# Hybrid layer: gated recurrence branch, indexed sparse attention branch, merge, normalisation

A Trainium2 kernel in raw Bass, and a series of changes to it. Each change is traced through the code, then its result is given.

The PE runs projections in units of up to 256 weight columns, each product split into high and low parts, and the main loops on the compute engines follow one step counter `q` with four steps per unit. Side work hangs on steps: index scores and attention up to about step 68, and from step 64 on, for the recurrent branch, two pairs `p` of decay preparation (`Q_PREP`), near and far factors (`Q_NEAR`) and a tree of twelve products (`Q_TREE`, `TREE`, `TREE_AT`). Tree products alternate between two PSUM banks, `log_bank[idx % 2]`; the PE signals `log_full`, and ACT or DVE empties the bank and signals `log_out`. The buffers `dec`, `k_c`, `q_c`, `far`, `far_f`, `k_l` and `q_r` are reused between levels and pairs, and only counted semaphores such as `qk_done`, `far_done`, `proj_out` and `lo_dve` order the engines.

## The inputs

The reference program's inputs, by name, type and shape:

~~~text
x: float32 [1, 512, 1024]
w_in: float32 [1, 1024, 6728]
b_in: float32 [1, 6728]
w_up_a: float32 [1, 512, 1024]
w_up_b: float32 [1, 512, 1024]
w_out: float32 [1, 1024, 1024]
lb_logits: float32 [1, 512]
norm_a_g: float32 [1, 512]
rel_bias: float32 [32, 8]
ln_g: float32 [1, 1024]
ln_b: float32 [1, 1024]
~~~

## The kernel

This version passes the check below. Parts that the changes do not touch are left out, as marked.

~~~python
from contextlib import ExitStack
import numpy as np
import concourse.bass as bass
from concourse import mybir
F32 = mybir.dt.float32
F32R = mybir.dt.float32r
I32 = mybir.dt.int32
ALU = mybir.AluOpType
ACT = mybir.ActivationFunctionType
P = 128
D_MODEL, SEQ, DEPTH = 1024, 512, 1
D_A = D_B = 512
HEADS_A, HEADS_B, HEADS_I = 4, 8, 8
TOPK = min(256, SEQ // 4)
BUCKETS, MAX_DISTANCE = 32, 128
ALPHA = (2 * DEPTH) ** 0.25
LN_EPS, RMS_EPS = 1e-5, 1e-6
KT = D_MODEL // P
TB = SEQ // P
UW = 256
QSCALE = 64 ** -0.5
WSCALE = HEADS_I ** -0.5
NEG = -1e30
TAKEN = -3e38
F_FLOOR = -40.0
SEG = 64
NSEG = SEQ // SEG
LEVELS = (64, 32, 16, 8, 4, 2, 1)
UNITS = ["kiwi", "qi0", "qi1", "zb0", "zb1", "za0", "za1", "qb0", "kb0", "vb0", "qb1", "kb1", "vb1",
         "ia0", "ia1", "fa0", "fa1", "qa0", "qa1", "ga0", "ga1", "ga2", "ga3",
         "gb0", "gb1", "up0", "gb2", "up1", "gb3", "up2", "up3"]
NMAIN = len(UNITS)
NOUT = 4
NU = NMAIN + NOUT
COLUMNS = {"qa": 0, "fa": 512, "ia": 1024, "za": 1536, "qb": 2048, "kb": 2560, "vb": 3072, "zb": 3584,
           "qi": 4096, "ki": 4608, "wi": 4672, "ga": 4680, "gb": 5704}
WKI = 64 + HEADS_I
NPROJ = [sum(n != "kiwi" and not n.startswith("up") for n in UNITS[:u]) for u in range(NMAIN + 1)]
DOTS = [(b, h) for b in range(1, TB) for h in range(HEADS_I)]
ITEMS = [(b, 4 * g + h) for g in range(2) for b in range(TB) for h in range(4)]
GROUPS = [(g, b) for g in range(2) for b in range(TB)]
QK0 = len(DOTS)
TREE0 = QK0 + len(ITEMS)
N_CONSTS = 6
T5W = 3 * P
TREE = [("diag", 0), ("diag", 1), ("lv", 0), ("lv", 1), ("lv", 2), ("128", 0),
        ("lv", 3), ("256", 0), ("lv", 4), ("256", 1), ("lv", 5), ("lv", 6)]
NTREE = len(TREE)
Q_DOTS = 4 * 3
Q_ITEM = [39 + 2 * (i // 2) if i < 16 else 55 + 4 * ((i - 16) // 2) // 3 for i in range(len(ITEMS))]
Q_GROUP = [Q_ITEM[4 * n + 3] + 4 for n in range(len(GROUPS))]
Q_PREP = (64, 68)
Q_NEAR = (72, 78)
Q_TREE = (73, 82)
TREE_AT = (0, 0, 1, 1, 2, 3, 3, 4, 4, 5, 5, 6)
Q_MERGE = Q_TREE[1] + 10
LO_DVE = (0, 1) + tuple(range(Q_PREP[0] // 4 + 1, Q_MERGE // 4 + 2))
ROUNDS = TOPK // 8
DMA_SCRATCH, CONST_BYTES, ALIGNED = 4096, 128, 6144
FAR_COPIES = [sum(b >= 2 and h % 4 < 2 for b, h in ITEMS[:i + 1]) for i in range(len(ITEMS))]
def topk_rounds():
    plan = {}
    for b, first, per in ((1, 18, 1.8), (2, 27, 1.8), (3, 36, 1.8)):
        for r in range(ROUNDS):
            plan.setdefault(first + int(r / per), []).append((b, r))
    return plan
def hybrid_kernel(nc, x_t, x_tok, w_units, w_kiwi, b_cols, b_ia, b_vb, lb_cols, g_cols, rel_bias,
                  ln_g, ln_b, one_hot, ident, causal, tree_masks, out):
    with ExitStack() as ctx:
        def sb(name, shape, dt=F32, stack=ctx):
            return stack.enter_context(nc.sbuf_tensor(name, shape, dt))
        def sem(name):
            return ctx.enter_context(nc.semaphore(name))
# ... lines 74 to 150 left out
        ps = [ctx.enter_context(nc.psum_tensor(f"bank{i}", [P, 512], F32)) for i in range(8)]
# ... lines 152 to 155 left out
        t5_row = nc.dram_tensor("t5_row", [HEADS_B, T5W], F32).ap()
# ... lines 157 to 173 left out
        proj_out = [sem(f"proj_out{j}") for j in range(2)]
        log_full, log_out = sem("log_full"), [sem(f"log_out{j}") for j in range(2)]
        turn_full, turn_out = sem("turn_full"), [sem(f"turn_out{j}") for j in range(2)]
        pv_done, recur_done = sem("pv_done"), sem("recur_done")
        out_out = [sem(f"out_out{j}") for j in range(2)]
        up_out = [sem(f"up_out{j}") for j in range(4)]
        w_idx_done, relu_used, pen_done = sem("w_idx_done"), sem("relu_used"), sem("pen_done")
        logit_pre, exp_done, rcp_done, norm_done = (sem(n) for n in ("logit_pre", "exp_done", "rcp_done", "norm_done"))
        z_sig, gate_a_done = sem("z_sig"), sem("gate_a_done")
        f_dve, f_act, cum_done, k_done = (sem(n) for n in ("forget_dve", "forget_act", "cum_done", "k_done"))
        seg_decay, rl_done, near_done = sem("seg_decay"), sem("rl_done"), sem("near_done")
        reset_set, far_done = sem("reset_set"), sem("far_done")
        dist_end, dist_done = sem("dist_end"), sem("dist_done")
        fac_done, qk_done = sem("fac_done"), sem("qk_done")
        sq_done, rms_done, branch_a = (sem(n) for n in ("sq_done", "rms_done", "branch_a"))
        o_hi_done, o_lo_done = sem("o_hi_done"), sem("o_lo_done")
        mix_done, m_hi_done, m_lo_done = (sem(n) for n in ("mix_done", "m_hi_done", "m_lo_done"))
        y_full, y_aggr = sem("y_full"), sem("y_aggr")
        ln_log, ln_rstd, y_done = sem("ln_log"), sem("ln_rstd"), sem("y_done")
        rounds = topk_rounds()
        def unit_width(u):
            return WKI if u < NMAIN and UNITS[u] == "kiwi" else UW
        def raw(u):
            return kiwi_raw if u == 0 else w_raw[:, u % 2, :].rearrange("p (k n) -> p k n", k=KT)
        def split_target(u, kiwi, over_x, ring):
# ... lines 199 to 203 left out
            return ring[:, u % 2, :, :]
        def wait_split_target(eng, u):
            gb3, up2, up3 = (UNITS.index(n) for n in ("gb3", "up2", "up3"))
            last = {NMAIN: gb3, NMAIN + 1: gb3, NMAIN + 2: up2, NMAIN + 3: up3}.get(u, u - 2)
            if last >= 1:
                eng.wait_ge(part_done, parts(last, 1))
        def parts(u, i):
            return 2 * u + i if u else 1
        def wait_lo(eng, u, n):
            if u in LO_DVE:
                eng.wait_ge(lo_dve, 4 * LO_DVE.index(u) + n)
            else:
                eng.wait_ge(lo_done, 4 * (u - sum(d < u for d in LO_DVE)) + n)
        def wait_proj_out(eng, name, i):
            eng.wait_ge(proj_out[i], NPROJ[UNITS.index(name)] + 1)
        def wait_log_out(eng, idx):
            eng.wait_ge(log_out[idx % 2], idx // 2 + 1)
        def wait_turn_out(eng, idx):
            eng.wait_ge(turn_out[idx % 2], idx // 2 + 1)
        def wait_tree_out(eng, p):
            wait_log_out(eng, TREE0 + NTREE * (p + 1) - 2)
            wait_log_out(eng, TREE0 + NTREE * (p + 1) - 1)
        def wait_lvl_multiplied(eng, p, lv):
            eng.wait_ge(log_full, TREE0 + NTREE * p + TREE.index(("lv", lv)) + 1)
        def items_at(q):
            return [i for i in range(len(ITEMS)) if Q_ITEM[i] == q]
        def groups_at(q):
            return [n for n in range(len(GROUPS)) if Q_GROUP[n] == q]
        def rows(h):
            return slice(64 * (h % 2), 64 * (h % 2) + 64)
        def queries(b):
            return slice(b * P, b * P + P)
        def tree_at(q):
            return [(p, n) for p in range(2) for n in range(NTREE) if Q_TREE[p] + TREE_AT[n] == q]
        def flat(ap):
            return ap.rearrange("p a t -> p (a t)")
        def groups(tile, h):
            return tile.rearrange("p (n w) -> p n w", w=2 * h)
        def strided(base, dims):
            return bass.AP(base.tensor, base.offset, [list(base.ap[0])] + dims)
        def forget_tiles(p):
            return (dec_1, log_1) if p else (dec, k_c)
        def att_blocks(a, h=None):
            step = SEQ + P
            if h is None:
                return strided(att[:, a, 0, 0:P], [[step, TB], [1, P]])
            return strided(att[:, a, 0, h:P], [[step, TB], [2 * h, 64 // h], [1, h]])
        def z_part(n):
            return (z_b if n < 4 else z_a)[:, n % 4, :]
        def wait_dist(eng, p, lv):
            eng.wait_ge(dist_done, 6 * p + lv)
        def part_out_at(q):
            u, i = (q // 4 - 1, 1) if q % 4 == 0 else (q // 4, 0)
            if u < 0 or q % 2 or not UNITS[u][2:].isdigit():
                return None
            return UNITS[u][:2], 2 * int(UNITS[u][2]) + i
        def merged_at(q):
            part = part_out_at(q)
            return part[1] if part and part[0] == "up" else None
        def level_distance(engine, p, lv):
            h = LEVELS[lv]
            c = groups(flat(cum[:, 2 * p:2 * p + 2, :]), h)
            return engine.tensor_tensor(groups(dec[:, lv % 2, :], h), c,
                                        c[:, :, h - 1:h].broadcast_to([P, 2 * SEQ // (2 * h), 2 * h]), ALU.subtract)
        block = ctx.enter_context(nc.Block())
        @block.sync
        def _(sp):
            def load_half(u, a):
                c = slice(a * KT // 2 * UW, (a + 1) * KT // 2 * UW)
                sp.dma_start(w_raw[:, u % 2, c], w_units[u - 1][:, c]).then_inc(w_in[u % 2][a], 16)
# ... lines 274 to 304 left out
        def _(pe):
            def split_product(dst, a_hi, a_lo, b_hi, b_lo, first, last):
                nc.tensor.matmul(dst, a_hi, b_hi, start=first, stop=False)
                nc.tensor.matmul(dst, a_hi, b_lo, start=False, stop=False)
                return nc.tensor.matmul(dst, a_lo, b_hi, start=False, stop=last)
            def wait_piece(u, k):
                if k % 2 == 0:
                    wait_lo(pe, u, k // 2 + 1)
                if u == 0:
                    pe.wait_ge(x_lo_done, k + 1)
            def wait_bank(u, i):
                if NPROJ[u]:
                    pe.wait_ge(proj_out[i], NPROJ[u])
# ... lines 318 to 329 left out
                def kiwi(k):
                    wait_piece(0, k)
                    return split_product(kiwi_bank[0:WKI, :], kiwi_hi[:, k, :], kiwi_lo[:, k, :],
                                         x_hi[:, k, :], x_lo[:, k, :], k == 0, k == KT - 1)
# ... lines 334 to 390 left out
            def log_slot(idx):
                if idx >= 2:
                    wait_log_out(pe, idx - 2)
                return log_bank[idx % 2]
# ... lines 395 to 406 left out
            def scores(i):
                b, h = ITEMS[i]
                dst = log_slot(QK0 + i)
                if b == 0 and h % 2 == 0:
                    wait_proj_out(pe, f"qb{h // 4}", h // 2 % 2)
                    wait_proj_out(pe, f"kb{h // 4}", h // 2 % 2)
# ... lines 413 to 423 left out
            def attend(i):
# ... lines 425 to 427 left out
                wait_turn_out(pe, i + 1)
                if b == 0 and h % 4 == 0:
                    wait_proj_out(pe, f"vb{h // 4}", 0)
                    wait_proj_out(pe, f"vb{h // 4}", 1)
                if h % 4 == 0 and n >= 2:
                    pe.wait_ge(out_out[n % 2], n // 2)
                for c in range(b + 1):
                    for e in range(2):
                        mm = nc.tensor.matmul(out_bank[n % 2][rows(e), queries(h % 4 // 2)],
                                              v_b[:, c, (h + e) * 64:(h + e) * 64 + 64],
                                              prob_t[:, (i + e) % 4, queries(c)], start=(c == 0), stop=(c == b),
                                              skip_group_check=True)
                        if c == b:
                            mm.then_inc(pv_done, 1)
            def tree(p, n):
                kind, m = TREE[n]
                idx = TREE0 + NTREE * p + n
                dst = log_slot(idx)
                if kind == "diag":
                    pe.wait_ge(k_done, 2 * (p + 1))
                    wait_proj_out(pe, f"qa{p}", m)
                    for t in range(TB):
                        mm = nc.tensor.matmul(dst[:, queries(t)], k_a[:, 2 * p + m, queries(t)],
                                              q_a[:, 2 * p + m, queries(t)], start=True, stop=True)
                elif kind == "lv":
                    if m == 0:
                        pe.wait_ge(near_done, 2 * p + 2)
                    else:
                        pe.wait_ge(qk_done, 2 * (6 * p + m))
                    for a in range(2):
                        for t in range(TB):
                            c = (a * TB + t) * 64
                            if m == 0:
                                parts = ((k_l[:, a, t * P:t * P + 64], q_r[:, a, t * P + 64:t * P + P], 0, 0),)
                            else:
                                key = k_c[:, (m - 1) % 2, a * SEQ + t * P:a * SEQ + t * P + P]
# ... lines 464 to 468 left out
                            for keys, later, row, col in parts:
                                mm = nc.tensor.matmul(dst[row:row + keys.shape[-1], c + col:c + col + later.shape[-1]],
                                                      keys, later, start=True, stop=True)
                elif kind == "128":
                    pe.wait_ge(far_done, 6 * p + 4)
                    for a in range(2):
                        for t in range(2):
                            mm = nc.tensor.matmul(dst[:, queries(2 * a + t)], far[:, 0, a, queries(t)],
                                                  far[:, 1, a, queries(t)], start=True, stop=True)
                else:
                    pe.wait_ge(far_done, 6 * p + 6)
                    for t in range(2):
                        mm = nc.tensor.matmul(dst[:, t * 256:t * 256 + 256], far[:, 2, m, queries(t)],
# ... lines 482 to 500 left out
            def side(q):
                if q == 8:
                    turn_wi()
                for i in range(2 * (q - Q_DOTS), 2 * (q - Q_DOTS) + 2):
                    if 0 <= i < len(DOTS):
                        dots(i)
                for i in items_at(q - 3)[::2]:
                    attend(i)
                for i in items_at(q - 2):
                    turn_probs(i)
                for i in items_at(q):
                    scores(i)
                for p, n in tree_at(q):
                    tree(p, n)
                for h in range(HEADS_A):
                    if q == Q_TREE[h // 2] + 8:
                        recur(h)
                    if q == Q_TREE[h // 2] + 9:
                        mean_square(h)
            def t5_table():
                pe.wait_ge(table_in, 32)
                pe.wait_ge(w_idx_done, 1)
                nc.tensor.matmul(turn_bank[0][0:HEADS_B, 0:T5W], rel_sb[:], hot_sb[:], start=True,
                                 stop=True).then_inc(table_full, 1)
# ... lines 525 to 559 left out
        def _(act):
            def round_tiles(u, k):
                nc.scalar.activation(split_target(u, kiwi_hi, x_hi, w_hi)[:, k, :], raw(u)[:, k, :],
                                     ACT.Copy).then_inc(hi_done, 1)
# ... lines 564 to 571 left out
            def round_x(k):
                act.wait_ge(x_in[k], 16)
                nc.scalar.activation(x_hi[:, k, :], x_raw[:, k, :], ACT.Copy).then_inc(x_hi_done, 1)
# ... lines 575 to 643 left out
            def forget(p, n):
                d, log_sig = forget_tiles(p)
                act.wait_ge(f_dve, 4 * p + (1, 1, 2, 2, 4)[n])
                if n in (1, 3):
                    act.wait_ge(f_act, 5 * p + (1, 0, 3)[n - 1])
                if n == 0:
                    if p == 0:
                        act.wait_ge(lb_step, 4)
                        nc.scalar.activation(lb[:, 6, :], lb[:, 5, :], ACT.Ln, bias=1.0, scale=-1.0).then_inc(lb_log, 1)
                    nc.scalar.activation(d[:, 0, :], d[:, 0, :], ACT.Exp).then_inc(f_act, 1)
                elif n == 1:
                    nc.scalar.activation(d[:, 0, :], d[:, 0, :], ACT.Ln, bias=1.0).then_inc(f_act, 1)
                elif n == 2:
                    nc.scalar.activation(d[:, 1, :], d[:, 1, :], ACT.Exp, scale=-1.0).then_inc(f_act, 1)
                elif n == 3:
                    act.wait_ge(lb_log, 1)
                    for a in range(2):
                        c = slice(a * SEQ, a * SEQ + SEQ)
                        nc.scalar.activation(d[:, 1, c], d[:, 1, c], ACT.Ln, bias=1.0,
                                             scale=lb[:, 5, 2 * p + a:2 * p + a + 1]).then_inc(f_act, 1)
                else:
                    for a in range(2):
                        nc.scalar.activation(k_a[:, 2 * p + a, :], log_sig[:, 1, a * SEQ:a * SEQ + SEQ], ACT.Exp,
                                             bias=lb[:, 6, 2 * p + a:2 * p + a + 1]).then_inc(k_done, 1)
            def near_factors(p):
                act.wait_ge(cum_done, 2 * (p + 1))
                cp = cum[:, 2 * p:2 * p + 2, :]
                if p:
                    wait_lvl_multiplied(act, 0, 0)
                    act.wait_ge(far_done, 6)
                else:
                    act.wait_ge(reset_set, 1)
                nc.scalar.activation(far_g[:], cp[:, :, SEG - 1::SEG], ACT.Exp).then_inc(seg_decay, 1)
                ends = cp[:, :, SEG - 1::SEG]
                for dst, src in ((far_f[:, 0, :, 0:4:2], ends[:, :, 1:8:4]), (far_f[:, 1, :, 1:4:2], ends[:, :, 2:8:4]),
                                 (far_f[:, 2, :, 2:3], ends[:, :, 3:4]), (far_f[:, 3, :, 1:2], ends[:, :, 4:5])):
                    nc.scalar.activation(dst, src, ACT.Exp).then_inc(seg_decay, 1)
                nc.scalar.activation(q_r[:], cp, ACT.Exp).then_inc(rl_done, 1)
                act.wait_ge(dist_end, p + 1)
                nc.scalar.activation(k_l[:], k_l[:], ACT.Exp).then_inc(rl_done, 1)
            def level_factors(p, lv):
                wait_dist(act, p, lv)
                h = LEVELS[lv]
                v = groups(dec[:, lv % 2, :], h)
                nc.scalar.activation(v[:, :, h:2 * h], v[:, :, h:2 * h], ACT.Exp).then_inc(fac_done, 1)
                nc.scalar.activation(v[:, :, 0:h], v[:, :, 0:h], ACT.Exp, scale=-1.0).then_inc(fac_done, 1)
            def tree_copy(p, n):
                kind, m = TREE[n]
                if kind == "diag" or (kind == "lv" and m >= 2):
                    return
                idx = TREE0 + NTREE * p + n
                act.wait_ge(log_full, idx + 1)
                bank = log_bank[idx % 2]
                if kind == "lv":
                    for d in range(2):
                        wait_log_out(act, TREE0 + NTREE * p + d)
                    h = LEVELS[m]
                    for row, col in ((0, 0),) if m == 0 else ((0, 0), (64, 32)):
                        keys = slice(row, row + h)
                        src = bank[keys, :].rearrange("p (a t n) -> p a t n", a=2, t=TB)[:, :, :, col:col + h]
                        base = att[keys, 0, 0, row + h:row + 2 * h]
                        ins = nc.scalar.activation(strided(base, [[TB * SEQ, 2], [SEQ + P, TB], [1, h]]), src, ACT.Copy)
                elif kind == "128":
                    for a in range(2):
                        ins = nc.scalar.activation(
                            strided(att[:, a, 0, P:2 * P], [[2 * (SEQ + P), 2], [1, P]]),
                            bank[:, 2 * a * P:2 * a * P + 2 * P].rearrange("p (t n) -> p t n", t=2), ACT.Copy)
                else:
                    ins = nc.scalar.activation(att[:, m, 0:2, 2 * P:SEQ],
                                               bank[:].rearrange("p (t n) -> p t n", t=2), ACT.Copy)
                ins.then_inc(log_out[idx % 2], 1)
            def squares(h):
                act.wait_ge(recur_done, h + 1)
                if h >= 2:
                    act.wait_ge(branch_a, h - 1)
                nc.scalar.activation(square[:, h % 2, :], out_bank[h % 2][:], ACT.Square).then_inc(sq_done, 1)
# ... lines 720 to 727 left out
            def round_merged(m):
                act.wait_ge(mix_done, m + 1)
                nc.scalar.activation(m_hi[:, m, :], mix[:, m % 2, :], ACT.Copy).then_inc(m_hi_done, 1)
            def side(q):
                for i in range(2 * (q - Q_DOTS), 2 * (q - Q_DOTS) + 2):
                    if 0 <= i < len(DOTS):
                        relu(i)
                for i in items_at(q):
                    softmax_exp(i)
                for i in items_at(q):
                    normalise(i)
                for p in range(2):
                    at = q - Q_PREP[p]
                    if at == 0:
                        forget(p, 0)
                        forget(p, 1)
                    if at == 1:
                        forget(p, 2)
                        forget(p, 3)
                    if at == 2:
                        forget(p, 4)
                    if q == Q_NEAR[p] - 1:
                        near_factors(p)
                for p in range(2):
                    for lv in range(max(1, q - Q_TREE[p] + 2), min(6, q - Q_TREE[p] + 2) + 1):
                        level_factors(p, lv)
                for p, n in tree_at(q):
                    tree_copy(p, n)
                for h in range(HEADS_A):
                    if q == Q_TREE[h // 2] + 8:
                        squares(h)
                    if q == Q_TREE[h // 2] + 9:
                        inverse_rms(h)
            nc.scalar.preload_act_table_set("sigmoid_and_others")
            act.dma_start(kiwi_raw[:].rearrange("p k n -> p (k n)"), w_kiwi).then_inc(kiwi_in, 16)
            act.dma_start(bias[:], b_cols).then_inc(early_in, 16)
            act.dma_start(id_sb[:], ident).then_inc(early_in, 16)
# ... lines 765 to 784 left out
            for q in range(4 * NMAIN):
                u, j = q // 4, q % 4
                if j == 0 and u >= 1:
                    leave_bank(u - 1, 1)
                elif j == 2 and u >= 1:
                    leave_bank(u, 0)
                elif q == 7:
# ... lines 792 to 829 left out
        def _(dve):
            steps = [0]
            def link(ins):
                steps[0] += 1
                ins.then_inc(dve_step, 1)
                dve.wait_ge(dve_step, steps[0])
            def split_x(k):
                dve.wait_ge(x_hi_done, k + 1)
                nc.vector.tensor_tensor(x_lo[:, k, :], x_raw[:, k, :], x_hi[:, k, :].bitcast(F32),
                                        ALU.subtract).then_inc(x_lo_done, 1)
            def lower_bound():
                nc.vector.tensor_tensor(lb[:, 1, :], lb[:, 0, :], lb[:, 0, :], ALU.subtract).then_inc(lb_step, 1)
                dve.wait_ge(lb_exp, 1)
                nc.vector.reciprocal(lb[:, 3, :], lb[:, 2, :]).then_inc(lb_step, 1)
                dve.wait_ge(lb_step, 2)
                nc.vector.tensor_tensor(lb[:, 4, :], lb[:, 2, :], lb[:, 3, :], ALU.mult).then_inc(lb_step, 1)
                dve.wait_ge(lb_step, 3)
                nc.vector.tensor_tensor(lb[:, 5, :], lb[:, 4, :], lb[:, 4, :], ALU.subtract).then_inc(lb_step, 1)
                dve.wait_ge(lb_step, 4)
            def turn_t5(h):
                dve.wait_ge(t5_in, 16)
                src = t5_turned[:, h:h + 4, 2 * P - 1:2 * P]
                nc.vector.tensor_copy(t5[:, h:h + 4, :], strided(src, [[2 * P, 4], [-1, 2 * P]])).then_inc(t5_done, 1)
            def leave_bank(u, i):
                name = UNITS[u]
                kind = name[:2]
                if name == "kiwi" and i == 0:
                    dve.wait_ge(k_hi_done, 1)
                    dve.wait_ge(wi_done, 1)
                    nc.vector.scalar_tensor_tensor(out=k_lo2[0:64, :], in0=kiwi_bank[0:64, :],
                                                   scalar=bias[0:64, 2 * u:2 * u + 1], in1=k_hi2[0:64, :].bitcast(F32),
                                                   op0=ALU.add, op1=ALU.subtract).then_inc(kiwi_out, 1)
                    dve.wait_ge(kiwi_out, 1)
                    nc.vector.tensor_copy(k_lo2[64:P, :], k_lo2[0:64, :]).then_inc(k_twice, 1)
# ... lines 864 to 954 left out
            def forget(p, n):
                f = flat(cum[:, 2 * p:2 * p + 2, :])
                d, logs = forget_tiles(p)
                log_sig = logs[:, 0, :]
                if n == 0:
                    if p:
                        dve.wait_ge(pv_done, len(ITEMS))
                    wait_proj_out(dve, f"fa{p}", 0)
                    wait_proj_out(dve, f"fa{p}", 1)
                    nc.vector.scalar_tensor_tensor(out=d[:, 0, :], in0=f, scalar=-1.0, in1=f, op0=ALU.mult,
                                                   op1=ALU.min).then_inc(f_dve, 1)
                    nc.vector.tensor_scalar(d[:, 1, :], f, F_FLOOR, None, ALU.max).then_inc(f_dve, 1)
                elif n == 1:
                    dve.wait_ge(f_act, 5 * p + 2)
                    nc.vector.scalar_tensor_tensor(out=log_sig, in0=f, scalar=0.0, in1=d[:, 0, :], op0=ALU.min,
                                                   op1=ALU.subtract).then_inc(f_dve, 1)
                    dve.wait_ge(f_dve, 4 * p + 3)
                    nc.vector.tensor_tensor(logs[:, 1, :], log_sig, f, ALU.subtract).then_inc(f_dve, 1)
                else:
                    dve.wait_ge(f_dve, 4 * p + 4)
                    dve.wait_ge(f_act, 5 * p + 5)
                    link(nc.vector.tensor_tensor(log_sig, log_sig, d[:, 1, :], ALU.add))
                    dve.wait_ge(reset_set, 3)
                    for a in range(2):
                        nc.vector.tensor_tensor_scan(cum[:, 2 * p + a, :], reset[:], log_sig[:, a * SEQ:a * SEQ + SEQ],
                                                     0.0, ALU.mult, ALU.add).then_inc(cum_done, 1)
            def near_products(p):
                dve.wait_ge(rl_done, 2 * p + 2)
                dve.wait_ge(k_done, 2 * (p + 1))
                wait_proj_out(dve, f"qa{p}", 0)
                wait_proj_out(dve, f"qa{p}", 1)
                nc.vector.tensor_tensor(q_r[:], q_r[:], q_a[:, 2 * p:2 * p + 2, :], ALU.mult).then_inc(near_done, 1)
                nc.vector.tensor_tensor(k_l[:], k_l[:], k_a[:, 2 * p:2 * p + 2, :], ALU.mult).then_inc(near_done, 1)
            def far_factors(p):
                dve.wait_ge(seg_decay, 5 * (p + 1))
                for dst, x, y in ((far_f[:, 2, :, 1:2], far_f[:, 2, :, 2:3], far_g[:, :, 2:3]),
# ... lines 991 to 993 left out
                    link(nc.vector.tensor_tensor(dst, x, y, ALU.mult))
            def far_products_128(p):
                dve.wait_ge(near_done, 2 * p + 2)
                if p:
                    dve.wait_ge(log_full, TREE0 + NTREE)
                for kind, (src, quad0) in enumerate(((k_l, 0), (q_r, 2))):
                    for a in range(2):
                        s4 = src[:, a, :].rearrange("p (b s t) -> p b s t", b=2, t=SEG)[:, :, quad0:quad0 + 2, :]
                        f4 = far_f[:, kind, a, :].rearrange("p (b s) -> p b s", b=2)
                        nc.vector.tensor_tensor(far[:, kind, a, :].rearrange("p (b s t) -> p b s t", b=2, t=SEG), s4,
                                                f4.unsqueeze(3).broadcast_to([P, 2, 2, SEG]),
                                                ALU.mult).then_inc(far_done, 1)
            def far_products_256(p):
                for kind, (src, half) in enumerate(((k_l, 0), (q_r, 256)), 2):
                    s4 = src[:, :, half:half + 256].rearrange("p a (s t) -> p a s t", t=SEG)
                    nc.vector.tensor_tensor(far[:, kind, :, :].rearrange("p a (s t) -> p a s t", t=SEG), s4,
                                            far_f[:, kind, :, :].unsqueeze(3).broadcast_to([P, 2, 4, SEG]),
                                            ALU.mult).then_inc(far_done, 1)
            def end_distance(p):
                if p:
                    dve.wait_ge(far_done, 6)
                    wait_lvl_multiplied(dve, 0, 0)
                c = flat(cum[:, 2 * p:2 * p + 2, :]).rearrange("p (s t) -> p s t", t=SEG)
                dve.wait_ge(cum_done, 2 * (p + 1))
                nc.vector.tensor_tensor(flat(k_l[:]).rearrange("p (s t) -> p s t", t=SEG),
                                        c[:, :, SEG - 1:SEG].broadcast_to([P, 2 * NSEG, SEG]), c,
                                        ALU.subtract).then_inc(dist_end, 1)
            def distance(p, lv):
                if lv > 2:
                    dve.wait_ge(qk_done, 2 * (6 * p + lv - 2))
                level_distance(nc.vector, p, lv).then_inc(dist_done, 1)
            def level_products(p, lv):
                h = LEVELS[lv]
                ring = (lv - 1) % 2
                dve.wait_ge(fac_done, 2 * (6 * p + lv))
                if lv > 2:
                    wait_lvl_multiplied(dve, p, lv - 2)
                elif p:
                    wait_lvl_multiplied(dve, 0, lv + 4)
                v = groups(dec[:, lv % 2, :], h)
                q = groups(flat(q_a[:, 2 * p:2 * p + 2, :]), h)
                k = groups(flat(k_a[:, 2 * p:2 * p + 2, :]), h)
                nc.vector.tensor_tensor(flat(q_c[:, ring]).rearrange("p (n t) -> p n t", t=h), v[:, :, h:2 * h],
                                        q[:, :, h:2 * h], ALU.mult).then_inc(qk_done, 1)
                nc.vector.tensor_tensor(groups(k_c[:, ring, :], h)[:, :, 0:h], v[:, :, 0:h], k[:, :, 0:h],
                                        ALU.mult).then_inc(qk_done, 1)
            def tree_place(p, n):
                kind, m = TREE[n]
                if kind in ("128", "256") or (kind == "lv" and m < 2):
                    return
                idx = TREE0 + NTREE * p + n
                bank = log_bank[idx % 2]
                dve.wait_ge(log_full, idx + 1)
                if kind == "diag":
                    if p:
                        dve.wait_ge(recur_done, m + 1)
                    else:
                        dve.wait_ge(k_done, 4)
                    nc.vector.tensor_tensor(att_blocks(m), bank[:].rearrange("p (t n) -> p t n", t=TB),
                                            id_sb[:].unsqueeze(1).broadcast_to([P, TB, P]),
                                            ALU.mult).then_inc(log_out[idx % 2], 1)
                    return
                h = LEVELS[m]
                link_level(p, m)
                for a in range(2):
                    src = strided(bank[:, a * 256:a * 256 + 256], [[64, TB], [h, 64 // h], [1, h]])
                    mask = strided(masks_sb[:, m - 2, :], [[0, TB], [h, 64 // h], [1, h]])
                    ins = nc.vector.copy_predicated(att_blocks(a, h), mask, src)
                ins.then_inc(log_out[idx % 2], 1)
            def link_level(p, lv):
                wait_log_out(dve, TREE0 + NTREE * p + TREE.index(("lv", lv - 1)))
            def gate_branch_a(h):
                dve.wait_ge(rms_done, h + 1)
# ... lines 1067 to 1074 left out
            def split_lo(u, j):
                dve.wait_ge(hi_done, 2 * u + j // 2 + 1)
                k = slice(2 * j, 2 * j + 2)
                nc.vector.tensor_tensor(split_target(u, kiwi_lo, x_lo, w_lo)[:, k, :], raw(u)[:, k, :],
                                        split_target(u, kiwi_hi, x_hi, w_hi)[:, k, :].bitcast(F32),
                                        ALU.subtract).then_inc(lo_dve, 1)
            def split_branches(j):
                z = z_a if j < 2 else z_b
                dve.wait_ge(branch_a, HEADS_A)
                dve.wait_ge(o_hi_done, j + 1)
                nc.vector.tensor_tensor(flat(o_lo[:, 2 * j:2 * j + 2, :]), flat(z[:, 2 * j % 4:2 * j % 4 + 2, :]),
                                        flat(o_hi[:, 2 * j:2 * j + 2, :]).bitcast(F32),
                                        ALU.subtract).then_inc(o_lo_done, 1)
            def merge(m):
                u = UNITS.index(f"up{m // 2}")
# ... lines 1090 to 1103 left out
                nc.vector.tensor_tensor(m_lo[:, m, :], mx, m_hi[:, m, :].bitcast(F32),
                                        ALU.subtract).then_inc(m_lo_done, 1)
            def residual(t, half):
                c = slice(half * 512, half * 512 + 512)
# ... lines 1108 to 1112 left out
            def side(q):
                u, j = q // 4, q % 4
                if j == 0 and u >= 1:
                    leave_bank(u - 1, 1)
                if j == 2 and u >= 1:
                    leave_bank(u, 0)
                if q == 7:
# ... lines 1120 to 1127 left out
                for i in items_at(q):
                    logits(i)
                for b, r in rounds.get(q, ()):
                    topk_round(b, r)
                for i in items_at(q)[::2]:
                    invert_sums(i)
                if u and u + 1 in LO_DVE:
                    for piece in ((), (0,), (1, 2), (3,))[j]:
                        split_lo(u + 1, piece)
                for p in range(2):
                    if q in (Q_PREP[p], Q_PREP[p] + 1, Q_PREP[p] + 2):
                        forget(p, q - Q_PREP[p])
                    if q == Q_NEAR[p] - 1:
                        end_distance(p)
                    if q == Q_NEAR[p]:
                        near_products(p)
                    if q == Q_NEAR[p] + 1:
                        far_factors(p)
                for p in range(2):
                    at = q - Q_TREE[p]
                    if at == -1:
                        distance(p, 1)
                        distance(p, 2)
                    if 1 <= at <= 5:
                        level_products(p, at + 1)
                    if 1 <= at <= 3:
                        distance(p, at + 3)
                for p, n in tree_at(q):
                    tree_place(p, n)
                for p in range(2):
                    at = q - Q_TREE[p]
                    if at == 0:
                        level_products(p, 1)
                        distance(p, 3)
                    if at == 2:
                        far_products_128(p)
                    if at == 3:
                        far_products_256(p)
                for h in range(HEADS_A):
                    if q == Q_TREE[h // 2] + 9:
                        gate_branch_a(h)
                if Q_MERGE <= q < Q_MERGE + 4:
                    split_branches(q - Q_MERGE)
                m = merged_at(q)
                if m is not None:
                    merge(m)
            split_lo(0, 0)
            split_x(0)
            split_lo(0, 1)
# ... lines 1177 to 1205 left out
            for t in range(TB):
# ... lines 1207 to 1211 left out
                for c in (slice(0, 512), slice(512, 1024)):
                    y = y_sb[:, t, c]
                    link(nc.vector.scalar_tensor_tensor(out=y, in0=y, scalar=aggr[:, t, 0:1], in1=ln_gb[:, 0, c],
                                                        op0=ALU.subtract, op1=ALU.mult))
                    nc.vector.scalar_tensor_tensor(out=y, in0=y, scalar=rstd[:, t, 1:2], in1=ln_gb[:, 1, c],
                                                   op0=ALU.mult, op1=ALU.add).then_inc(y_done, 1)
        @block.gpsimd
        def _(pool):
            nc.gpsimd.memset(ones_sb[:], 1.0 / P)
            nc.gpsimd.memset(eps[:, 0:1], RMS_EPS)
            nc.gpsimd.memset(eps[:, 1:2], LN_EPS).then_inc(pool_set, 1)
            def split_lo(u, j):
                pool.wait_ge(hi_done, 2 * u + j // 2 + 1)
                k = slice(2 * j, 2 * j + 2)
                nc.gpsimd.tensor_tensor(split_target(u, kiwi_lo, x_lo, w_lo)[:, k, :], raw(u)[:, k, :],
                                        split_target(u, kiwi_hi, x_hi, w_hi)[:, k, :].bitcast(F32),
                                        ALU.subtract).then_inc(lo_done, 1)
            def bias_and_penalty(i):
                b, h = ITEMS[i]
                if i == 0:
                    pool.wait_ge(consts_in, 16 * N_CONSTS)
                if h % 4 == 0:
                    pool.wait_ge(t5_done, h // 4 + 1)
                if h == 0 and b:
                    pool.wait_ge(pen_done, b)
                if i >= 2:
                    wait_log_out(pool, QK0 + i - 2)
                n = (b + 1) * P
                if b >= 2 and h % 4 < 2:
                    nc.gpsimd.tensor_copy(logit[:, i % 2, 0:n - 2 * P], pen[b][:, 0:n - 2 * P]).then_inc(logit_far, 1)
                band = min(n, 2 * P)
                nc.gpsimd.tensor_tensor(logit[:, i % 2, n - band:n], t5[:, h, 2 * P - band:],
                                        pen[b][:, n - band:] if b else causal_sb[:], ALU.add).then_inc(logit_pre, 1)
            def make_reset():
                pool.wait_ge(pen_done, TB - 1)
                nc.gpsimd.memset(far_f[:], 1.0).then_inc(reset_set, 1)
                nc.gpsimd.memset(reset[:], 1.0).then_inc(reset_set, 1)
                pool.wait_ge(reset_set, 2)
                nc.gpsimd.memset(reset[:, 0:SEQ:SEG], 0.0).then_inc(reset_set, 1)
            def side(q):
                j = q % 4
                u = q // 4 + 1
                if u >= 2 and u not in LO_DVE:
                    for piece in ((0,), (1, 2), (3,), ())[j]:
                        split_lo(u, piece)
                if q == Q_ITEM[0] - 1:
                    bias_and_penalty(0)
                    bias_and_penalty(1)
                for i in items_at(q):
                    if i + 2 < len(ITEMS):
                        bias_and_penalty(i + 2)
                if q == Q_PREP[0] - 1:
                    make_reset()
            for q in range(4 * NMAIN):
                side(q)
            for u in range(NMAIN + 1, NU):
                for j in range(4):
                    split_lo(u, j)
def t5_one_hot():
    d = np.arange(T5W) - (P - 1)
    exact = BUCKETS // 2
    large = exact + (np.log(np.maximum(d, 1).astype(np.float32) / np.float32(exact))
                     / np.float32(np.log(MAX_DISTANCE / exact)) * (BUCKETS - exact)).astype(np.int32)
    bucket = np.where(d < exact, np.maximum(d, 0), np.minimum(large, BUCKETS - 1))
    hot = np.zeros((BUCKETS, T5W), np.float32)
    hot[bucket, np.arange(T5W)] += 1.0
    hot[BUCKETS - 1] -= 1.0
    return hot
def tree_level_masks():
    key, n = np.arange(P)[:, None], np.arange(64)[None, :]
    return np.stack([(key // (2 * h) == n // h) & (key % (2 * h) < h) for h in LEVELS[2:]], 1).astype(np.int32)
def kernel(**inputs):
# ... lines 1284 to 1287 left out
    def unit(rows_by_tile):
        return rows_by_tile.reshape(KT, P, -1).transpose(1, 0, 2).reshape(P, -1)
    units, b_cols = [], np.zeros((P, 2 * NMAIN), np.float32)
    for u, name in enumerate(UNITS):
        kind = name[:2]
        if name == "kiwi":
            ki = COLUMNS["ki"]
            w_kiwi = unit(w_in[:, ki:ki + WKI])
            b_cols[0:WKI, 2 * u] = b_in[ki:ki + WKI]
        elif kind == "up":
            c = slice(int(name[2]) * UW, int(name[2]) * UW + UW)
            units.append(unit(np.concatenate([a["w_up_a"][0][:, c], a["w_up_b"][0][:, c]], 0)))
# ... lines 1300 to 1317 left out
    args = [nc.dram_tensor(f"in_{k}", v.shape, mybir.dt.from_np(v.dtype), kind="ExternalInput").ap()
            for k, v in arrays.items()]
    out = nc.dram_tensor("out_0", (TB, P, D_MODEL), F32, kind="ExternalOutput").ap()
# ... lines 1321 to 1324 left out
~~~

## The check

Each version is built for the chip and then run in the instruction-level simulator with its race detector on. The run must end, and the outputs must be finite and agree with the reference within bounds. A version can fail by a data race (a PSUM bank conflict among them), a semaphore race, a deadlock, NaN or inf, wrong values, a read of memory that it has not written, or a refusal by the build. The simulator fills memory that was never written with NaN and refuses most reads of bytes that still belong to an earlier tile.

## Change 1, to the kernel above

This one passes the check and is taken as given; some later changes start from it.

~~~diff
--- before.py
+++ after.py
@@ -50,9 +50,9 @@
 Q_ITEM = [39 + 2 * (i // 2) if i < 16 else 55 + 4 * ((i - 16) // 2) // 3 for i in range(len(ITEMS))]
 Q_GROUP = [Q_ITEM[4 * n + 3] + 4 for n in range(len(GROUPS))]
 Q_PREP = (64, 68)
-Q_NEAR = (72, 78)
+Q_NEAR = (72, 77)
 Q_TREE = (73, 82)
-TREE_AT = (0, 0, 1, 1, 2, 3, 3, 4, 4, 5, 5, 6)
+TREE_AT = (0, 0, 1, 1, 2, 2, 3, 3, 4, 4, 5, 6)
 Q_MERGE = Q_TREE[1] + 10
 LO_DVE = (0, 1) + tuple(range(Q_PREP[0] // 4 + 1, Q_MERGE // 4 + 2))
 ROUNDS = TOPK // 8
@@ -183,7 +183,7 @@
         f_dve, f_act, cum_done, k_done = (sem(n) for n in ("forget_dve", "forget_act", "cum_done", "k_done"))
         seg_decay, rl_done, near_done = sem("seg_decay"), sem("rl_done"), sem("near_done")
         reset_set, far_done = sem("reset_set"), sem("far_done")
-        dist_end, dist_done = sem("dist_end"), sem("dist_done")
+        dist_end, dist_pool, dist_dve = sem("dist_end"), sem("dist_pool"), sem("dist_dve")
         fac_done, qk_done = sem("fac_done"), sem("qk_done")
         sq_done, rms_done, branch_a = (sem(n) for n in ("sq_done", "rms_done", "branch_a"))
         o_hi_done, o_lo_done = sem("o_hi_done"), sem("o_lo_done")
@@ -251,7 +251,10 @@
         def z_part(n):
             return (z_b if n < 4 else z_a)[:, n % 4, :]
         def wait_dist(eng, p, lv):
-            eng.wait_ge(dist_done, 6 * p + lv)
+            if lv % 2:
+                eng.wait_ge(dist_dve, 3 * p + lv // 2 + 1)
+            else:
+                eng.wait_ge(dist_pool, 3 * p + lv // 2)
         def part_out_at(q):
             u, i = (q // 4 - 1, 1) if q % 4 == 0 else (q // 4, 0)
             if u < 0 or q % 2 or not UNITS[u][2:].isdigit():
@@ -749,7 +752,7 @@
                     if q == Q_NEAR[p] - 1:
                         near_factors(p)
                 for p in range(2):
-                    for lv in range(max(1, q - Q_TREE[p] + 2), min(6, q - Q_TREE[p] + 2) + 1):
+                    for lv in {0: (1,), 1: (2, 3), 2: (4,), 3: (5,), 4: (6,)}.get(q - Q_TREE[p], ()):
                         level_factors(p, lv)
                 for p, n in tree_at(q):
                     tree_copy(p, n)
@@ -1009,19 +1012,10 @@
                     nc.vector.tensor_tensor(far[:, kind, :, :].rearrange("p a (s t) -> p a s t", t=SEG), s4,
                                             far_f[:, kind, :, :].unsqueeze(3).broadcast_to([P, 2, 4, SEG]),
                                             ALU.mult).then_inc(far_done, 1)
-            def end_distance(p):
-                if p:
-                    dve.wait_ge(far_done, 6)
-                    wait_lvl_multiplied(dve, 0, 0)
-                c = flat(cum[:, 2 * p:2 * p + 2, :]).rearrange("p (s t) -> p s t", t=SEG)
-                dve.wait_ge(cum_done, 2 * (p + 1))
-                nc.vector.tensor_tensor(flat(k_l[:]).rearrange("p (s t) -> p s t", t=SEG),
-                                        c[:, :, SEG - 1:SEG].broadcast_to([P, 2 * NSEG, SEG]), c,
-                                        ALU.subtract).then_inc(dist_end, 1)
             def distance(p, lv):
-                if lv > 2:
+                if lv > 1:
                     dve.wait_ge(qk_done, 2 * (6 * p + lv - 2))
-                level_distance(nc.vector, p, lv).then_inc(dist_done, 1)
+                level_distance(nc.vector, p, lv).then_inc(dist_dve, 1)
             def level_products(p, lv):
                 h = LEVELS[lv]
                 ring = (lv - 1) % 2
@@ -1137,8 +1131,6 @@
                 for p in range(2):
                     if q in (Q_PREP[p], Q_PREP[p] + 1, Q_PREP[p] + 2):
                         forget(p, q - Q_PREP[p])
-                    if q == Q_NEAR[p] - 1:
-                        end_distance(p)
                     if q == Q_NEAR[p]:
                         near_products(p)
                     if q == Q_NEAR[p] + 1:
@@ -1147,11 +1139,18 @@
                     at = q - Q_TREE[p]
                     if at == -1:
                         distance(p, 1)
-                        distance(p, 2)
-                    if 1 <= at <= 5:
-                        level_products(p, at + 1)
-                    if 1 <= at <= 3:
-                        distance(p, at + 3)
+                    if at == 1:
+                        level_products(p, 2)
+                        far_products_128(p)
+                    if at == 2:
+                        level_products(p, 3)
+                        distance(p, 5)
+                    if at == 3:
+                        level_products(p, 4)
+                    if at == 4:
+                        level_products(p, 5)
+                    if at == 5:
+                        level_products(p, 6)
                 for p, n in tree_at(q):
                     tree_place(p, n)
                 for p in range(2):
@@ -1160,8 +1159,6 @@
                         level_products(p, 1)
                         distance(p, 3)
                     if at == 2:
-                        far_products_128(p)
-                    if at == 3:
                         far_products_256(p)
                 for h in range(HEADS_A):
                     if q == Q_TREE[h // 2] + 9:
@@ -1248,6 +1245,23 @@
                 nc.gpsimd.memset(reset[:], 1.0).then_inc(reset_set, 1)
                 pool.wait_ge(reset_set, 2)
                 nc.gpsimd.memset(reset[:, 0:SEQ:SEG], 0.0).then_inc(reset_set, 1)
+            def end_distance(p):
+                pool.wait_ge(cum_done, 2 * (p + 1))
+                if p:
+                    pool.wait_ge(far_done, 6)
+                    wait_lvl_multiplied(pool, 0, 0)
+                c = flat(cum[:, 2 * p:2 * p + 2, :]).rearrange("p (s t) -> p s t", t=SEG)
+                nc.gpsimd.tensor_tensor(flat(k_l[:]).rearrange("p (s t) -> p s t", t=SEG),
+                                        c[:, :, SEG - 1:SEG].broadcast_to([P, 2 * NSEG, SEG]), c,
+                                        ALU.subtract).then_inc(dist_end, 1)
+            def distance(p, lv):
+                if lv == 2 and p == 0:
+                    pool.wait_ge(cum_done, 2)
+                elif lv == 2:
+                    pool.wait_ge(qk_done, 12)
+                else:
+                    pool.wait_ge(qk_done, 2 * (6 * p + lv - 2))
+                level_distance(nc.gpsimd, p, lv).then_inc(dist_pool, 1)
             def side(q):
                 j = q % 4
                 u = q // 4 + 1
@@ -1262,6 +1276,16 @@
                         bias_and_penalty(i + 2)
                 if q == Q_PREP[0] - 1:
                     make_reset()
+                for p in range(2):
+                    if q == Q_NEAR[p] - 1:
+                        end_distance(p)
+                    at = q - Q_TREE[p]
+                    if at == -1:
+                        distance(p, 2)
+                    if at == 1:
+                        distance(p, 4)
+                    if at == 3:
+                        distance(p, 6)
             for q in range(4 * NMAIN):
                 side(q)
             for u in range(NMAIN + 1, NU):
~~~

## Change 2, on top of change 1

~~~diff
--- before.py
+++ after.py
@@ -43,8 +43,8 @@
 TREE0 = QK0 + len(ITEMS)
 N_CONSTS = 6
 T5W = 3 * P
-TREE = [("diag", 0), ("diag", 1), ("lv", 0), ("lv", 1), ("lv", 2), ("128", 0),
-        ("lv", 3), ("256", 0), ("lv", 4), ("256", 1), ("lv", 5), ("lv", 6)]
+TREE = [("diag", 0), ("diag", 1), ("lv", 0), ("lv", 1), ("128", 0), ("lv", 2),
+        ("256", 0), ("lv", 3), ("256", 1), ("lv", 4), ("lv", 5), ("lv", 6)]
 NTREE = len(TREE)
 Q_DOTS = 4 * 3
 Q_ITEM = [39 + 2 * (i // 2) if i < 16 else 55 + 4 * ((i - 16) // 2) // 3 for i in range(len(ITEMS))]
@@ -1159,6 +1159,8 @@
                         level_products(p, 1)
                         distance(p, 3)
                     if at == 2:
+                        far_products_128(p)
+                    if at == 3:
                         far_products_256(p)
                 for h in range(HEADS_A):
                     if q == Q_TREE[h // 2] + 9:
~~~

The change moves "128" and both "256" entries earlier in `TREE`, and adds a call of `far_products_128` under `at == 2` and moves that of `far_products_256` from `at == 2` to `at == 3`. Two things are to be checked: whether `far_done` thresholds `6 * p + 4` and `6 * p + 6` still imply that the `far` slices read are written, and whether every write of `far` is ordered against the PE's reads of it.

The version it starts from already calls `far_products_128(p)` under `at == 1`, and that call stays. Each call adds 4 to `far_done` and `far_products_256(p)` adds 2, so p = 0 now adds 4, 4 and 2 at steps 74, 75 and 76. Threshold 4 still means that the first call is complete. Threshold 6 is reached after two products of the second call, while `far[:, 2]` and `far[:, 3]` are written only in step 76.

The second call's rewrite of `far[:, 0]` and `far[:, 1]` follows `tree_place(0, 5)`, whose `log_full` wait for `("lv", 2)` includes "128"; that order holds. The order for "256" does not.

The same count breaks ACT first. `near_factors(1)` at step 76 waits for `far_done` 6, then overwrites `far_f`. Increments 7 and 8, the second call's `q_r` products, read `far_f[:, 1]`, so the write of `far_f[:, 1, :, 1:4:2]` races with them. The PE reaches "256" later: its log slot needs ACT's step 75 copy of "128", and a quarter of projection matmuls separates its side steps.

Verdict: it fails with a data race.

Result: the version failed with a data race.

~~~text
RaceCondition: Single-core race (core 0)
WRITE(far_f) without proper synchronization with prior op READ(far_f) which is DVE instruction #350, but this WRITE is only synchronized with DVE instructions through #349.
Prior Instruction I-4460 : DVE TensorTensor out=[dt.float32@far_set+512:[[2048, 128], [1, 256]]] in=[dt.float32@q_r_set+128:[[1024, 128], [256, 2], [1, 128]], dt.float32@far_f_set+8:[[32, 128], [1, 4], [0, 64]]] op=AluOpType.mult  update:S[far_done]++1
Current Instruction I-3439 : ACT Activation out=[dt.float32@far_f_set+9:[[32, 128], [2, 4]]] in=[dt.float32@cum_set+1215:[[2048, 128], [256, 4]], 0, 1, 0] func=ActivationFunctionType.Exp  update:S[seg_decay]++1
~~~

## Change 3, on top of change 1

This one passes the check and is taken as given; a later change starts from it.

~~~diff
--- before.py
+++ after.py
@@ -50,7 +50,7 @@
 Q_ITEM = [39 + 2 * (i // 2) if i < 16 else 55 + 4 * ((i - 16) // 2) // 3 for i in range(len(ITEMS))]
 Q_GROUP = [Q_ITEM[4 * n + 3] + 4 for n in range(len(GROUPS))]
 Q_PREP = (64, 68)
-Q_NEAR = (72, 77)
+Q_NEAR = (70, 77)
 Q_TREE = (73, 82)
 TREE_AT = (0, 0, 1, 1, 2, 2, 3, 3, 4, 4, 5, 6)
 Q_MERGE = Q_TREE[1] + 10
@@ -448,7 +448,6 @@
                 dst = log_slot(idx)
                 if kind == "diag":
                     pe.wait_ge(k_done, 2 * (p + 1))
-                    wait_proj_out(pe, f"qa{p}", m)
                     for t in range(TB):
                         mm = nc.tensor.matmul(dst[:, queries(t)], k_a[:, 2 * p + m, queries(t)],
                                               q_a[:, 2 * p + m, queries(t)], start=True, stop=True)
~~~

## Change 4, on top of change 1

~~~diff
--- before.py
+++ after.py
@@ -43,16 +43,16 @@
 TREE0 = QK0 + len(ITEMS)
 N_CONSTS = 6
 T5W = 3 * P
-TREE = [("diag", 0), ("diag", 1), ("lv", 0), ("lv", 1), ("lv", 2), ("128", 0),
-        ("lv", 3), ("256", 0), ("lv", 4), ("256", 1), ("lv", 5), ("lv", 6)]
+TREE = [("diag", 0), ("diag", 1), ("lv", 0), ("lv", 1), ("128", 0), ("lv", 2),
+        ("256", 0), ("lv", 3), ("256", 1), ("lv", 4), ("lv", 5), ("lv", 6)]
 NTREE = len(TREE)
 Q_DOTS = 4 * 3
 Q_ITEM = [39 + 2 * (i // 2) if i < 16 else 55 + 4 * ((i - 16) // 2) // 3 for i in range(len(ITEMS))]
 Q_GROUP = [Q_ITEM[4 * n + 3] + 4 for n in range(len(GROUPS))]
 Q_PREP = (64, 68)
-Q_NEAR = (72, 77)
+Q_NEAR = (72, 78)
 Q_TREE = (73, 82)
-TREE_AT = (0, 0, 1, 1, 2, 2, 3, 3, 4, 4, 5, 6)
+TREE_AT = (0, 0, 1, 1, 2, 3, 3, 4, 4, 5, 5, 6)
 Q_MERGE = Q_TREE[1] + 10
 LO_DVE = (0, 1) + tuple(range(Q_PREP[0] // 4 + 1, Q_MERGE // 4 + 2))
 ROUNDS = TOPK // 8
~~~

The change moves "128" and both "256" entries earlier in `TREE` and restores the former `Q_NEAR` and `TREE_AT` values. Two things are to be checked: whether `level_products` can meet its `wait_lvl_multiplied` when level `lv - 2` is multiplied in the same step, without a circular wait through `log_out`, and whether the `far_done` thresholds for "128" and "256" match the writes of `far`.

For p = 0, `level_products` of levels 4, 5 and 6 run at steps 76, 77 and 78 and wait for `("lv", 2)`, `("lv", 3)` and `("lv", 4)`, entries 5, 7 and 9, multiplied in those same steps. Entry 5 needs `qk_done` 4 (step 74) and the slot of entry 3, which ACT copies at 74. Entry 7 needs `qk_done` 6 (step 75) and entry 5's slot, placed by DVE at 76. Entry 9 needs `qk_done` 8 (step 76) and entry 7's slot, placed at 77. Between them, "256" entries 6 and 8 take slots that ACT empties at 75 and 76. Every need lies in an earlier step, so no circle closes through `log_out`.

`far_products_128(p)` runs once, under `at == 1`, adding 4; `far_products_256(p)` runs once, under `at == 2`, adding 2. The PE asks for `6 * p + 4` at offset 2 and `6 * p + 6` at offsets 3 and 4, exactly those totals. Pair 1's rewrite waits for `TREE0 + NTREE`, all twelve products of pair 0, and `near_factors(1)` at step 77 rewrites `far_f` only behind `far_done` 6, after its last reader.

Verdict: it passes the check.

Result: the version passed the check.

## Change 5, on top of change 3

~~~diff
--- before.py
+++ after.py
@@ -43,8 +43,8 @@
 TREE0 = QK0 + len(ITEMS)
 N_CONSTS = 6
 T5W = 3 * P
-TREE = [("diag", 0), ("diag", 1), ("lv", 0), ("lv", 1), ("lv", 2), ("128", 0),
-        ("lv", 3), ("256", 0), ("lv", 4), ("256", 1), ("lv", 5), ("lv", 6)]
+TREE = [("diag", 0), ("diag", 1), ("lv", 0), ("lv", 1), ("128", 0), ("lv", 2),
+        ("256", 0), ("lv", 3), ("256", 1), ("lv", 4), ("lv", 5), ("lv", 6)]
 NTREE = len(TREE)
 Q_DOTS = 4 * 3
 Q_ITEM = [39 + 2 * (i // 2) if i < 16 else 55 + 4 * ((i - 16) // 2) // 3 for i in range(len(ITEMS))]
@@ -1158,6 +1158,8 @@
                         level_products(p, 1)
                         distance(p, 3)
                     if at == 2:
+                        far_products_128(p)
+                    if at == 3:
                         far_products_256(p)
                 for h in range(HEADS_A):
                     if q == Q_TREE[h // 2] + 9:
~~~

The change moves "128" and both "256" entries earlier in `TREE`, and adds a `far_products_128` call under `at == 2` and moves the `far_products_256` call from `at == 2` to `at == 3`. Two things are to be checked: whether `far_done` at `6 * p + 6` implies that `far[:, 2]` and `far[:, 3]` hold the current pair's products, and whether all `far_done` increments per pair agree with waits that assume six.

`far_products_256(p)` writes `far[:, 2]` and `far[:, 3]`, now under `at == 3`, step 76 for p = 0; the PE's `("256", 0)` stands at step 76 too. `far_products_128(p)` remains under `at == 1` and is called again under `at == 2`. The count is therefore 4 after step 74, 8 after 75 and 10 after 76. The value 6 is reached on the second product of the repeated call and says nothing about `far[:, 2]` or `far[:, 3]`.

Several waits take 6 as a pair's total. `near_factors(1)`, at ACT's step 76, waits for `far_done` 6 and then writes `far_f`. The repeated call's increments 7 and 8 multiply `q_r` by `far_f[:, 1]`, and no wait holds ACT's write of `far_f[:, 1, :, 1:4:2]` behind them: a race.

The other faults are met later. `end_distance(1)` follows `distance(0, 6)` on Pool, which needs `qk_done` 8 from DVE's step 76. "256" needs the log slot that ACT's step 75 copy of "128" frees, and a quarter of projection matmuls separates the PE's side steps.

Verdict: it fails with a data race.

Result: the version failed with a data race.

~~~text
RaceCondition: Single-core race (core 0)
WRITE(far_f) without proper synchronization with prior op READ(far_f) which is DVE instruction #350, but this WRITE is only synchronized with DVE instructions through #349.
Prior Instruction I-4456 : DVE TensorTensor out=[dt.float32@far_set+512:[[2048, 128], [1, 256]]] in=[dt.float32@q_r_set+128:[[1024, 128], [256, 2], [1, 128]], dt.float32@far_f_set+8:[[32, 128], [1, 4], [0, 64]]] op=AluOpType.mult  update:S[far_done]++1
Current Instruction I-3435 : ACT Activation out=[dt.float32@far_f_set+9:[[32, 128], [2, 4]]] in=[dt.float32@cum_set+1215:[[2048, 128], [256, 4]], 0, 1, 0] func=ActivationFunctionType.Exp  update:S[seg_decay]++1
~~~
